# A change to a kernel

A Trainium2 kernel in raw Bass. Each change is traced through the code before it is run; then its result is given, and at the end why.

## The inputs

From the reference program:

~~~python
D_MODEL = 1024
BATCH = 1
SEQ = 256
DEPTH = 2
N_MEM = 256
EPS = 1e-6
A_WIDTH = D_MODEL // 2
A_CONV = 3
B_HEADS = 8
B_HEAD_DIM = D_MODEL // (2 * B_HEADS)
DILATED_PATTERN = ((128, 1), (512, 4), (2048, 16))
C_HEADS = 8
C_HEAD_DIM = D_MODEL // C_HEADS
C_CONV = 4
C_CHUNK = 64
X_HEADS = 4
X_HEAD_DIM = 64
D_FF = 2816
N_EXPERTS = 8
TOP_K = 2
D_FF_EXPERT = D_FF // 2
N_EVEN = (DEPTH + 1) // 2
N_ODD = DEPTH // 2
N_META = 16
BLOCK = 128
D_INNER = 2 * D_MODEL
SSD_HEAD_DIM = 64
SSD_HEADS = D_INNER // SSD_HEAD_DIM
SSD_GROUPS = 8
SSD_HEADS_PER_GROUP = SSD_HEADS // SSD_GROUPS
SSD_STATE = 128
CONV_WIDTH = 4
CONV_DIM = D_INNER + 2 * SSD_GROUPS * SSD_STATE
ATTN_HEAD_DIM = 64
ATTN_Q_HEADS = D_MODEL // ATTN_HEAD_DIM
ATTN_KV_HEADS = ATTN_Q_HEADS // 4
ATTN_REP = ATTN_Q_HEADS // ATTN_KV_HEADS
D_ATTN = ATTN_Q_HEADS * ATTN_HEAD_DIM
D_KV = ATTN_KV_HEADS * ATTN_HEAD_DIM
WINDOW = 128
ROPE_THETA = 10000.0
N_BRANCH = 2
D_FF_2 = 4 * D_MODEL
def setup_inputs(seed=0):
    out = dict(first_inputs(seed))
    for name, value in second_inputs(seed + 1).items():
        if name != "x":
            out[name + "_2"] = value
    return out
def setup_inputs(seed=0):
    import zlib
    import numpy as np
    out = dict(_drawn_inputs(seed))
    spreads = {}
    factors = {'norm_xattn': 8.0,
     'ev_k_norm': 2.894,
     'xa_q_norm': 2.935,
     'norm1_g_2': 3.955,
     'b_gate_2': 8.0,
     'conv_b_2': 8.0,
     'd_skip_2': 64.0,
     'ssd_norm_g_2': 5.996,
     'q_norm_g_2': 8.0,
     'k_norm_g_2': 8.0,
     'sinks_2': 26.243,
     'norm2_g_2': 2.953}
    for name, (base, spread) in spreads.items():
        noise = np.random.default_rng([zlib.crc32(name.encode()), seed]).standard_normal(out[name].shape)
        drawn = base * np.exp(spread * noise) if base else spread * noise
        out[name] = jnp.asarray(drawn.astype(out[name].dtype))
    for name, factor in factors.items():
        out[name] = (out[name] * factor).astype(out[name].dtype)
    return out
~~~

## The kernel

This version passes the check below. Parts that the changes do not touch are left out, as marked.

~~~python
from contextlib import ExitStack
import numpy as np
import concourse.bass as bass
from concourse import mybir
F32 = mybir.dt.float32
F32R = mybir.dt.float32r
U32 = mybir.dt.uint32
ALU = mybir.AluOpType
ACT = mybir.ActivationFunctionType
AX_X = mybir.AxisListType.X
P = 128
D = 1024
KD = D // P
SEQ = 256
EPS = 1e-6
# ... lines 16 to 19 left out
A_CONV = 3
D_FF = 2816
N_EXPERTS = 8
D_FFE = D_FF // 2
# ... lines 24 to 28 left out
N_META = 16
L2 = SEQ + N_META
# ... lines 31 to 34 left out
FF2 = 4 * D
CONV2 = 4
# ... lines 37 to 39 left out
SLOT = 2048
# ... lines 41 to 57 left out
        self.name, self.iters, self.slots, self.units, self.unit0 = name, iters, slots, units, unit0
        self.parts, self.part_end, self.last_part, self.first_used = 0, [], [0] * len(slots), []
        seen = set()
        for unit in units:
# ... lines 62 to 71 left out
    plan, order = {}, []
# ... lines 73 to 109 left out
        plan[name] = segs
# ... lines 111 to 114 left out
    for seg in order:
        looped = seg.iters > 1
        assert not looped or len(seg.slots) % RING == 0
        seg.unit_base, seg.part_base, seg.slot_base = units_before, parts_before, slots_before
        n, nu, npart = len(seg.slots), len(seg.units), seg.parts
        seg.ring = [(position + j) % RING for j in range(n)]
# ... lines 121 to 126 left out
        seg.dram_base = slots_before - reread
# ... lines 128 to 130 left out
        seen = list(fills)
        seg.full0, seg.full_step, seg.ring_free0, seg.split_free0 = [], [], [], []
# ... lines 133 to 157 left out
    for seg, after in zip(order, order[1:] + [None]):
        seg.after = after
        seg.split_cols = list(seg.slots)
# ... lines 161 to 167 left out
        s.ring, s.buf, s.full_step, s.split_cols = seg.ring, seg.buf, seg.full_step, seg.split_cols
# ... lines 169 to 171 left out
        s.unit_base = seg.unit_base + done * len(seg.units)
        s.part_base = seg.part_base + done * seg.parts
        s.slot_base = seg.slot_base + done * len(seg.slots)
        s.dram_base = seg.dram_base + done * len(seg.slots)
    a.after, b.after = b, seg.after
# ... lines 177 to 192 left out
    at, out = 0, {}
# ... lines 194 to 199 left out
        self.sem, self.base = sem, 0
    def at(self, n):
        return self.base + n
    def close(self, n):
        self.base += n
class Steps:
    def __init__(self, sem):
        self.sem, self.count = sem, 0
    def mark(self, ins):
        self.count += 1
        ins.then_inc(self.sem, 1)
        return self.count
    def link(self, eng, ins):
        eng.wait_ge(self.sem, self.mark(ins))
# ... lines 214 to 217 left out
        self.plan, self.order, self.n_slots = plan_stream()
# ... lines 219 to 224 left out
        self.part_done = self.sem("part_done")
        self.rounded = self.sem("slot_rounded")
        self.split = self.sem("slot_split")
        self.unit_free = self.sem("unit_free")
# ... lines 229 to 237 left out
        self.dve_steps = Steps(self.sem("dve_step"))
# ... lines 239 to 244 left out
        first = nc.lookup_mloc(self.router).addr + 4 * KD * N_EXPERTS
# ... lines 246 to 255 left out
        self.rstd = sb("rstd", [P, L2])
# ... lines 257 to 264 left out
        self.wh = [self.w_high[:, b, SHIFT:SHIFT + SLOT] for b in range(SPLITS)]
        self.wl = [self.w_low[:, b, SHIFT:SHIFT + SLOT] for b in range(SPLITS)]
# ... lines 267 to 269 left out
        self.ps = ctx.enter_context(nc.psum_tensor("ps", [P, 8, 512], F32))
    def sem(self, name):
        return self.ctx.enter_context(self.nc.semaphore(name))
    def counted(self, name):
        if name not in self.counts:
            self.counts[name] = Counted(self.sem(name))
        return self.counts[name]
    def par(self, name, first=0, n=1):
        at = self.par_at[name][0] + first
        return self.params[:, at:at + n]
    def par_dyn(self, name, first):
        return self.params[:, bass.ds(self.par_at[name][0] + first, 1)]
    def con(self, name, first=0, n=None, rows=P):
        at, size = self.con_at[name]
        return self.consts[0:rows, at + first:at + first + (size if n is None else n)]
# ... lines 285 to 303 left out
    def halves(self, T):
        v = self.act[:, 0:2 * KD * T].rearrange("p (i k t) -> p i k t", i=2, t=T)
        return v[:, 0], v[:, 1]
    def stage_end(self):
        self.stages += 1
        goal = 3 * self.stages
        for start in (self.block.tensor, self.block.scalar, self.block.vector):
            @start
            def _(eng):
                eng.drain().then_inc(self.stage_done, 1)
                eng.wait_ge(self.stage_done, goal)
# ... lines 315 to 320 left out
def at_dyn(view, first, n):
    return view[:, first:first + n] if isinstance(first, int) else view[:, bass.ds(first, n)]
def round_slot(p, act, seg, j, i):
    s = seg.ring[j]
    cols = seg.split_cols[j]
    act.wait_ge(p.full[s], i * seg.full_step[j] + seg.full0[j])
    if seg.split_free0[j] > 0:
        act.wait_ge(p.part_done, i * seg.parts + seg.split_free0[j])
    act.activation(p.split_of(seg)[0][seg.buf[j]][:, 0:cols], p.ring[:, s, 0:cols], ACT.Copy).then_inc(p.rounded, 1)
def rest_slot(p, dve, seg, j, i):
    s = seg.ring[j]
    cols = seg.split_cols[j]
    dve.wait_ge(p.rounded, i * len(seg.slots) + (seg.slot_base + j + 1))
    high, low = (half[seg.buf[j]][:, 0:cols] for half in p.split_of(seg))
    dve.tensor_tensor(low, p.ring[:, s, 0:cols], high.bitcast(F32),
                      ALU.subtract).then_inc(p.split, 1)
def next_slot(seg, j, i):
    if j + 1 < len(seg.slots):
        return seg, j + 1, i
    if seg.iters > 1:
        return seg, 0, i + 1
    return None if seg.after is None else (seg.after, 0, 0)
def same_buffers(seg, j, after):
# ... lines 344 to 358 stand in the diff
                        continue
                    number = seg.unit_base + j + 1
# ... lines 361 to 363 left out
                    for s in used:
                        b = seg.buf[s]
                        number = i * len(seg.slots) + (seg.slot_base + s + 1)
                        if s in seg.first_used[j]:
                            pe.wait_ge(p.rounded, number)
# ... lines 369 to 381 left out
                        mm.then_inc(p.part_done, 1)
            for i in range(seg.iters):
                body(i)
        pre_split = beside is not None and seg is p.plan[name][0]
# ... lines 386 to 392 stand in the diff
            beside()
        for unit_fn, split_fn, start in ((act_unit, round_slot, p.block.scalar), (dve_unit, rest_slot, p.block.vector)):
# ... lines 395 to 417 left out
def take_add(p, dst, T, per):
    def unit(dve, i, u, j, bank):
        out = at_dyn(dst, per * u, per)[:, :, 0:T]
        dve.tensor_tensor(out, bank, out, ALU.add).then_inc(p.unit_free, 1)
    return unit
# ... lines 423 to 429 stand in the diff
        act.activation(at_dyn(p.u, u, 1)[:, :, 0:T], at_dyn(src, u, 1)[:, :, 0:T], ACT.Square).then_inc(squares.sem, 1)
    def total():
        @p.block.gpsimd
        def _(pool):
            pool.wait_ge(squares.sem, squares.at(1))
            for k in range(1, KD - 1):
                pool.wait_ge(squares.sem, squares.at(k + 1))
                ins = pool.tensor_tensor(p.u[:, 0, 0:T], p.u[:, 0, 0:T], p.u[:, k, 0:T], ALU.add)
# ... lines 438 to 451 stand in the diff
    n = len(pairs)
    x_high, x_low = p.halves(T)
    sums, means, roots, normed, high, low = (p.counted(s) for s in ("sums_ready", "means_ready", "roots_ready", "normed", "high_ready", "low_ready"))
    @p.block.tensor
    def _(pe):
        keep_clock(p, pe, 19)
    @p.block.scalar
    def _(act):
        act.wait_ge(means.sem, means.at(1))
        act.activation(p.rstd[:, 0:T], p.rstd[:, 0:T], ACT.Sqrt).then_inc(roots.sem, 1)
        for c, ks in enumerate(pairs):
            act.wait_ge(normed.sem, normed.at(c + 1))
            act.activation(x_high[:, ks], p.u[:, ks, 0:T], ACT.Copy).then_inc(high.sem, 1)
    @p.block.vector
    def _(dve):
        dve.wait_ge(sums.sem, sums.at(1))
        dve.tensor_scalar(p.rstd[:, 0:T], p.ps[:, 7, 0:T], 1.0 / D, EPS, ALU.mult, ALU.add).then_inc(means.sem, 1)
        dve.wait_ge(roots.sem, roots.at(1))
        p.dve_steps.link(dve, dve.reciprocal(p.rstd[:, 0:T], p.rstd[:, 0:T]))
        for k in range(KD):
            ins = dve.scalar_tensor_tensor(p.u[:, k, 0:T], src[:, k, 0:T], p.par(gain, gain0 + k), p.rstd[:, 0:T], ALU.mult, ALU.mult)
            if k % 2:
                ins.then_inc(normed.sem, 1)
        for c, ks in enumerate(pairs):
            dve.wait_ge(high.sem, high.at(c + 1))
            dve.tensor_tensor(x_low[:, ks], p.u[:, ks, 0:T], x_high[:, ks].bitcast(F32), ALU.subtract).then_inc(low.sem, 1)
# ... lines 478 to 489 stand in the diff
        for c, chunk in enumerate(unit):
            for slot, k, col, xk, which in chunk[2 * part:2 * part + 2]:
                pe.matmul(p.ps[:, bank + c, 0:T], p.wh[b][:, col:col + P], x[0][:, xk, 0:T], start=(k == 0), stop=False)
    pe.wait_ge(p.split, seg.slot_base + s + 1)
    for c, chunk in enumerate(unit):
        for slot, k, col, xk, which in chunk:
            pe.matmul(p.ps[:, bank + c, 0:T], p.wl[b][:, col:col + P], x[0][:, xk, 0:T], start=False, stop=False)
    middle(pe)
    for part in range(KD // 2):
        pe.wait_ge(low.sem, low.at(part + 1 - KD // 2))
        for c, chunk in enumerate(unit):
# ... lines 501 to 503 left out
def unit_parts(p, pe, seg, bank, x, T, ready, done):
    unit = seg.units[0]
# ... lines 506 to 509 left out
    for part in range(KD // 2):
        ready(pe, part)
        for c, chunk in enumerate(unit):
# ... lines 513 to 517 left out
    for c, chunk in enumerate(unit):
        for slot, k, col, xk, which in chunk:
# ... lines 520 to 525 left out
    def _(pe):
        for g, (i, o, n, c0, m) in enumerate(groups):
            if g >= 4:
                pe.wait_ge(moved.sem, moved.at(g - 3))
            for c in range(m):
                mm = pe.transpose(p.ps[0:n, 4 + g % 4, c * P:(c + 1) * P], src[:, c0 + c, o:o + n], p.con("ident"))
            mm.then_inc(turned.sem, 1)
    @p.block.scalar
    def _(act):
        for g, (i, o, n, c0, m) in enumerate(groups):
            act.wait_ge(turned.sem, turned.at(g + 1))
            act.activation(dst[0:n, i, c0 * P:(c0 + m) * P], p.ps[0:n, 4 + g % 4, 0:m * P], ACT.Copy).then_inc(moved.sem, 1)
# ... lines 538 to 541 left out
    T = SEQ
    x_high, x_low = p.halves(T)
    sq = p.u[:, :, 0:T]
    turned, moved, squares, sums, means, roots, normed, high = (p.counted(s) for s in (
        "turned", "moved", "squares_ready", "sums_ready", "means_ready", "roots_ready", "normed", "high_ready"))
# ... lines 547 to 612 left out
    q, k, v, v_mem, v_tok, gains, q_scale, fill, conv, cat, at = work
# ... lines 614 to 616 left out
    T = SEQ
    seg = p.plan["open"][0]
    N = len(seg.units)
    mem_sq, at = p.area(at, KD, T)
    mem_n, at = p.area(at, 2, 2, T)
    sq = p.work[:, 0:8 * T].rearrange("p (b k t) -> p b k t", b=4, k=2)
    rstd = p.rstd[:, 0:T]
    squares, sums, means, roots, normed, high, low = (p.counted(s) for s in (
        "squares_ready", "sums_ready", "means_ready", "roots_ready", "normed", "high_ready", "low_ready"))
# ... lines 626 to 736 left out
def opening_attention(p, q, k, v_mem, v_tok, gains, q_scale, fill, conv, cat, split, at):
    T = SEQ
    seg, opened, after = p.plan["fill"][0], p.plan["open"][0], p.plan["ev_out"][0]
    HEADS = 2
    steps = [(hp, t) for hp in range(B_HEADS // HEADS) for t in range(2)]
    probs, at = p.area(at, 4, HEADS, T)
    turned_p, at = p.area(at, 3, HEADS * 2 * P)
    turned_p = turned_p.rearrange("p b (h n t) -> p b h n t", h=HEADS, n=2)
    small, at = p.area(at, 4, 4, HEADS)
    rows, at = p.area(at, T)
    rows = rows[0:16]
    picks = turned_p.rearrange("p b h n t -> p (b h n t)")[0:16, 0:16 * 64]
    sq = p.work[:, 0:8 * T].rearrange("p (b k t) -> p b k t", b=4, k=2)
    N, U = len(steps), len(seg.units)
# ... lines 751 to 753 left out
    high, v_turned, v_taken = p.counted("high_ready"), p.counted("v_turned"), p.counted("v_taken")
    sums, means, roots, inverse, spread, k_ok = (p.counted(s) for s in (
        "sums_ready", "means_ready", "roots_ready", "inverse_ready", "spread_ready", "keys_ready"))
    gated, first_tap, cat_high, cat_low, ready = (p.counted(s) for s in ("conv_product_ready", "first_tap_ready", "cat_high", "cat_low", "gains_ready"))
    PRE = 2
    gc, xc, padded = fill[:, 0:4], fill[:, 4:8], conv
# ... lines 760 to 765 left out
    def _(pool):
        pool.wait_ge(p.unit_free, seg.unit_base + 4)
        p.pool_steps.link(pool, pool.memset(padded[:, :, 0:A_CONV - 1], 0.0))
        pool.tensor_tensor(padded[:, :, A_CONV - 1:], gc, xc, ALU.mult).then_inc(gated.sem, 1)
# ... lines 770 to 816 left out
        for part in range(4):
# ... lines 818 to 824 left out
        for part in range(2):
# ... lines 826 to 849 left out
        unit_high(p, pe, after, 0, SCORE, split, T, part=slice(6, 8), begin=4)
# ... lines 851 to 917 left out
        mark, sem = p.dve_steps.mark, p.dve_steps.sem
# ... lines 919 to 1016 left out
def residual_high(p, act, seg, j, gain, g0, src=None):
    src = p.h1 if src is None else src
    T = src.shape[-1]
    high, squares = p.counted("residual_high"), p.counted("residual_squares")
    act.wait_ge(p.unit_free, seg.unit_base + j + 1)
    for c in (2 * j, 2 * j + 1):
        ins = act.activation(p.halves(T)[0][:, c], src[:, c, 0:T], ACT.Copy, scale=p.par(gain, g0 + c))
    ins.then_inc(high.sem, 1)
    act.activation(p.u[:, 2 * j:2 * j + 2, 0:T], src[:, 2 * j:2 * j + 2, 0:T], ACT.Square).then_inc(squares.sem, 1)
def residual_low(p, dve, j, gain, g0, src=None):
    src = p.h1 if src is None else src
    T = src.shape[-1]
    high, low = p.counted("residual_high"), p.counted("residual_low")
    dve.wait_ge(high.sem, high.at(j + 1))
    x_high, x_low = p.halves(T)
    for c in (2 * j, 2 * j + 1):
        ins = dve.scalar_tensor_tensor(x_low[:, c], src[:, c, 0:T], p.par(gain, g0 + c), x_high[:, c].bitcast(F32), ALU.mult, ALU.subtract)
# ... lines 1034 to 1037 left out
def cross_attention(p, layer, late=None):
    T, X = SEQ, X_HEADS
    q_seg, o_seg = p.plan[f"xa_q{layer}"][0], p.plan[f"xa_o{layer}"][0]
    at = p.a0 + 12032
    q, at = p.area(at, 2, T)
    q_sq, at = p.area(at, 2, T)
    probs, at = p.area(at, X, 2, T)
    turned_p, at = p.area(at, X, 2, T)
    out, at = p.split_area(at, 2, T)
    small, at = p.area(at, 5, X, 2)
    q_scale, at = p.area(at, 2, X)
    spare, at = p.area(at, 4)
# ... lines 1050 to 1215 left out
    def _(act):
        act.wait_ge(means.sem, means.at(1))
        act.activation(r, r, ACT.Sqrt).then_inc(roots.sem, 1)
    @p.block.vector
    def _(dve):
        dve.wait_ge(sums.sem, sums.at(1))
        dve.tensor_scalar(r, p.ps[:, ROWS_BANK, 0:SEQ], 1.0 / D, EPS, ALU.mult, ALU.add).then_inc(means.sem, 1)
        dve.wait_ge(roots.sem, roots.at(1))
        dve.reciprocal(r, r).then_inc(inverse.sem, 1)
        dve.wait_ge(inverse.sem, inverse.at(1))
# ... lines 1226 to 1247 left out
def hidden_low(p, chunks, per):
    low = p.counted("low_ready")
    def before(pe, i, j, n):
        if i == 0 and j == 0 and n % per == 0:
            pe.wait_ge(low.sem, low.at((n - chunks) // per + 1))
    return before
def dense_ffn(p):
    T, kt = SEQ, D_FF // P
    hidden, at = p.split_area(p.a0, kt, T)
# ... lines 1257 to 1260 left out
    act_part, dve_part, act_late, dve_late = gated_hidden(p, gate, silu, prod, first.unit_base, lambda part, u, j: at_dyn(hidden[part], u, 1)[:, 0])
    gemm(p, "ff_gu", [p.halves(T)], T, lambda act, i, u, j, bank: act_part(act, u, j), lambda dve, i, u, j, bank: dve_part(dve, u, u, j, bank),
         [(s, kt) for s in ("gate_scaled", "gate_ready", "product_ready", "high_ready", "low_ready")],
         lead_parts=(lambda pe, part: residual_parts(p, pe, part), lambda pe: row_sums(p, pe)), beside=lambda: row_roots(p),
         act_late=act_late, dve_late=dve_late)
    for name in ("sums_ready", "means_ready", "roots_ready", "inverse_ready"):
        p.counted(name).close(1)
    square, total = unit_squares(p, p.h1, p.plan["ff_down"][0], T)
    gemm(p, "ff_down", [hidden], T, act_unit=square, dve_unit=take_add(p, p.h1, T, 1), before=hidden_low(p, kt, 1))
    total()
def conv_silu(p, name, dst, T, weights, w0, n_chunks, bias, b0, units, at):
# ... lines 1272 to 1284 stand in the diff
                ins = act.activation(acc[:, b + c], bank[:, c], ACT.Copy, scale=w)
            else:
                ins = act.activation(acc[:, b + c], bank[:, c], ACT.Identity, scale=w, bias=p.par_dyn(bias, 2 * u + (b0 + c)))
        ins.then_inc(p.unit_free, 1)
    def act_late(act, u, j):
        b = 2 * (j % 2)
        act.wait_ge(step.sem, 6 * u + step.at(6))
        act.activation(at_dyn(dst, 2 * u, 2)[:, :, 0:T], acc[:, b:b + 2], ACT.Silu).then_inc(conved.sem, 1)
    def dve_unit(dve, i, u, j, bank):
        b = 2 * (j % 2)
        dve.wait_ge(p.unit_free, u + (unit_base + 1))
        for t in range(3):
            for c in range(2):
                if t:
# ... lines 1299 to 1305 stand in the diff
    x = norm(p, p.h1, "norm_mix", KD, T)
    (x,) = x
# ... lines 1308 to 1319 left out
    padded, _ = p.area(p.a0 + 24 * T + 3 * M * n, 4, T + 3)
    acc, _ = p.area(p.a0 + 24 * T + 2 * M * n, 4, T)
    pair, at_t = p.area(at, 2, H, 2)
# ... lines 1323 to 1330 left out
    sq = p.work[:, 0:8 * T].rearrange("p (b c t) -> p b c t", b=4, c=2)
# ... lines 1332 to 1336 left out
    S, _ = p.area(at_s, H, n)
# ... lines 1338 to 1349 left out
    U = len(seg.units)
    CONV, LAST = 12, U - 1
# ... lines 1352 to 1617 left out
        def square(j):
            if j >= 4:
                act.wait_ge(ssk_ok.sem, ssk_ok.at(1))
            act.wait_ge(conved.sem, conved.at(j + 1))
            act.activation(sq[:, j % 4], raw[:, 2 * j:2 * j + 2], ACT.Square).then_inc(squared.sem, 1)
# ... lines 1623 to 1886 left out
    def _(dve):
        link = p.dve_steps.link
        dve.wait_ge(ready.sem, ready.at(1))
        link(dve, dve.tensor_scalar(t[0], bank, bias, None, ALU.add))
        link(dve, dve.tensor_scalar(t[1], t[0], -1.0, None, ALU.mult))
        dve.tensor_tensor(t[1], t[0], t[1], ALU.min).then_inc(args.sem, 1)
        dve.wait_ge(tables.sem, tables.at(1))
        dve.tensor_scalar(t[2], t[1], 1.0, None, ALU.add).then_inc(args.sem, 1)
# ... lines 1895 to 1904 left out
    def _(act):
        act.wait_ge(ready.sem, ready.at(1))
        act.activation(na, a_log, ACT.Exp)
        act.wait_ge(args.sem, args.at(1))
        act.activation(t[1], t[1], ACT.Exp).then_inc(tables.sem, 1)
        act.wait_ge(args.sem, args.at(2))
        act.activation(t[3], t[2], ACT.Ln).then_inc(tables.sem, 1)
# ... lines 1912 to 1915 left out
def expert_areas(p):
# ... lines 1917 to 1919 left out
    hidden, at = p.split_area(at, D_FFE // P, P)
# ... lines 1921 to 1926 left out
TOKEN_GROUPS = ((0, 0, 0, 4), (0, 1, 0, 5), (1, 0, 0, 2), (1, 1, 0, 3), (0, 0, 4, 6), (0, 1, 4, 7), (1, 0, 4, 4), (1, 1, 4, 5))
def token_copies(p, act, u):
    h_tok = expert_areas(p)[0]
    turned, moved = p.counted("turned"), p.counted("moved")
    for g in ((), (), (0, 1), (2, 3, 4, 5, 6, 7))[u]:
        half, t, c0, bank = TOKEN_GROUPS[g]
        act.wait_ge(turned.sem, turned.at(g + 1))
        act.activation(h_tok[half][:, t, c0 * P:(c0 + 4) * P], p.ps[:, bank, :], ACT.Copy).then_inc(moved.sem, 1)
def moe(p):
# ... lines 1936 to 1942 stand in the diff
    silu, at = p.area(at, 2, 256)
    ohT = p.arena_r[:, at:at + 2 * T].rearrange("p (e t) -> p e t", t=T)
# ... lines 1945 to 1960 left out
    spare, at = p.area(at, 4)
    assert at <= p.third
    by_choice = lambda v: v.rearrange("p (t c) e -> p t c e", c=2)
    logits, masked, counted, totals_in, tokens, sums, means, roots, gaps, exps, weighed, placed = (p.counted(s) for s in (
        "logits_ready", "choice_ready", "ranks_ready", "totals_taken", "turned", "sums_ready", "means_ready", "roots_ready", "logit_gaps_ready",
        "router_exp_ready", "weights_ready", "slots_ready"))
    moved, gathered, x_high, x_low, rows_raw, rows_ok = (p.counted(s) for s in (
# ... lines 1968 to 1983 left out
    def _(pool):
        pool.wait_ge(p.params_loaded, 16)
        cleared = p.counted("corner_cleared")
        pool.wait_ge(cleared.sem, cleared.at(0))
        pool.tensor_tensor(p.router[:], p.par("router", 0, KD * E).rearrange("p (k e) -> p k e", e=E),
                           p.par("norm_ffn", KD, KD)[:, :, None].to_broadcast([P, KD, E]), ALU.mult).then_inc(router_ok.sem, 1)
    @p.block.tensor
    def _(pe):
# ... lines 1992 to 2177 left out
        evicted(N - 1, 6)
        for s in range(4):
# ... lines 2180 to 2190 stand in the diff
            act.wait_ge(p.part_done, seg.part_base + TILE_SLOTS * t + j + 1)
        def gate(t, u):
# ... lines 2193 to 2196 left out
            act.activation(silu[:, u % 2, 0:n], p.ps[:, u % 2, 0:n], ACT.Silu, scale=rows_of(t)[:, 0:1]).then_inc(gated.sem, 1)
        def hidden_high(t, u):
            c = width(u) // P
            act.wait_ge(turned.sem, turned.at(6 * t + u + 1))
            act.activation(hidden[0][:, 2 * u:2 * u + c], p.ps[:, 6 + u % 2, 0:c * P].rearrange("p (c t) -> p c t", t=P), ACT.Copy).then_inc(high.sem, 1)
# ... lines 2202 to 2225 left out
        for t in range(N):
            q, e = t // 2, t % 2
            for j in range(TILE_SLOTS):
# ... lines 2229 to 2246 left out
                if 1 <= n <= LAST - 3:
                    round_slot(p, act, *next_slot(seg, n + 1, 0))
# ... lines 2249 to 2256 stand in the diff
        link = p.dve_steps.link
        def gate(t, u):
# ... lines 2259 to 2261 left out
        def hidden_low(t, u):
            c = width(u) // P
            dve.wait_ge(high.sem, high.at(6 * t + u + 1))
            cs = slice(2 * u, 2 * u + c)
            dve.tensor_tensor(hidden[1][:, cs], p.ps[:, 6 + u % 2, 0:c * P].rearrange("p (c t) -> p c t", t=P), hidden[0][:, cs].bitcast(F32),
                              ALU.subtract).then_inc(low.sem, 1)
        def output_low(t):
            dve.wait_ge(y_ok.sem, y_ok.at(t + 1))
            halves = lambda v: v[:, t % 2].rearrange("p (b d) -> p b d", b=2)
# ... lines 2271 to 2347 left out
        for t in range(N):
            q, e = t // 2, t % 2
            for j in range(TILE_SLOTS):
# ... lines 2351 to 2370 left out
                if 1 <= n <= LAST - 3:
                    rest_slot(p, dve, *next_slot(seg, n + 1, 0))
                if (t, j) in later:
                    later[t, j]()
# ... lines 2375 to 2386 stand in the diff
    if j >= 18:
        return "gate", j - 14
    g = (j - 2) // 2
# ... lines 2390 to 2403 stand in the diff
    dt, acum = rows[0:H, 0], rows[0:H, 1]
    tmp, _ = p.area(at_q + 8 * T + 16, 5, T)
    t = [tmp[0:H, 0], dt, tmp[0:H, 1], tmp[0:H, 2], tmp[0:H, 3]]
    na = tmp[0:H, 4, 0:1]
    def small_rows(pe):
# ... lines 2409 to 2412 left out
    def decays():
        softplus.extend(softplus_rows(p, p.ps[0:H, 7, 0:T], p.par("dt_bias", l)[0:H], p.par("a_log", l)[0:H], t, na))
    def decay_sums(dve):
        p.dve_steps.link(dve, dve.tensor_scalar(t[0], dt, na, -1.0, ALU.mult, ALU.mult))
# ... lines 2417 to 2423 stand in the diff
    rest.unit0 = middle.unit0 + middle.iters * len(rest.units)
    earlier, last = split_segment(rest, 1)
# ... lines 2426 to 2431 stand in the diff
    e0 = early[:, 6 * H:6 * H + H * N_META].rearrange("p (h t) -> p h t", t=N_META)
    ddec0 = early[:, 6 * H + H * N_META:7 * H + H * N_META]
    tri = early[:, 7 * H + H * N_META:]
    M, W, A_META, COLS = N_META, SSD_R * SSD_P, 5, 6
# ... lines 2436 to 2443 left out
    mix_seg, seen = p.plan[f"mix{l}"][0], []
# ... lines 2445 to 2453 left out
    def take_meta(dve, g, j):
# ... lines 2455 to 2458 left out
        src = heads(p.ps[0:M, A_META, 0:W])
        ins = dve.tensor_tensor(heads(xdec0[0:M]), src, wide(ddec0[0:M, hs]), ALU.mult)
        if not skip:
            dve.tensor_tensor(heads(xdt0[0:M]), src, wide(cols[0:M, 0, 0, hs]), ALU.mult)
            cb = p.ps[0:M, A_META, 3 * P:3 * P + M][:, None, :].to_broadcast([M, SSD_R, M])
            ins = dve.tensor_tensor(mt0[0:M], e0[0:M, hs], cb, ALU.mult)
        ins.then_inc(meta_taken.sem, 1)
    def before(pe, i, j, n):
        seen.append(n)
        unit = (seen.count(0) + 1) / 2
        if n == 0 and unit == LAST_UNIT - 3:
            pe.wait_ge(acum_ok.sem, acum_ok.at(1))
            for ci, (o, m) in enumerate(CHUNKS2):
                pe.transpose(p.ps[0:m, COLS, ci * 64:ci * 64 + H], dt[:, o:o + m], p.con("ident", n=H, rows=H))
# ... lines 2473 to 2478 left out
    def act_late(act, u, j):
# ... lines 2480 to 2486 left out
    def dve_unit(dve, i, u, j, bank):
# ... lines 2488 to 2503 left out
        if u == 5:
# ... lines 2505 to 2511 stand in the diff
    y_split, _ = p.split_area(p.a0 + 16 * T, 16, S)
# ... lines 2513 to 2518 left out
    split, _ = p.split_area(p.a0 + 16 * T, 8, S)
# ... lines 2520 to 2522 left out
def unit_high(p, pe, seg, j, bank, x, T, first=0, part=slice(None), cs=(0, 1), apart=True, begin=0):
    unit = seg.units[j]
# ... lines 2525 to 2547 left out
def mix(p, l, x, xs, rows, q, kv, gates, y_split, v_tok, k_turned, q_scale, skip, at, spare, early):
    T, S = L2, L2 - skip
    H, R, G, W = SSD_HEADS, SSD_R, SSD_GROUPS, SSD_R * SSD_P
    seg = p.plan[f"mix{l}"][0]
    N, M = len(seg.units), N_META
# ... lines 2553 to 2579 left out
    A_FULL, A_META, Y, ST = 4, 5, 6, 7
# ... lines 2581 to 2616 left out
        def pair(i):
            if i == 0:
                return kv[:, 0:2], turned, 0
            return q[:, 2 * i - 2:2 * i, skip:T], turned[:, :, 0:S], skip
# ... lines 2621 to 2971 left out
def attention_down(p, l, q, kv, k_turned, v_tok, q_scale, skip, x, gates, S, at):
# ... lines 2973 to 2983 left out
    N, U = len(steps), len(seg.units)
# ... lines 2985 to 3165 left out
    def _(pe):
        x = p.halves(S)
        pe.wait_ge(moved.sem, moved.base)
        unit_high(p, pe, down, 0, bank(0), x, S, part=slice(6, 8))
        unit_low(p, pe, down, 0, bank(0), x, S)
        for j in range(1, N):
            unit_high(p, pe, down, j, bank(j), x, S)
            unit_low(p, pe, down, j, bank(j), x, S)
        pe.wait_ge(low.sem, low.at(N - 1))
        unit_high(p, pe, out, 0, bank(0), split, S, part=slice(0, 6))
        pe.wait_ge(low.sem, low.at(N))
        unit_high(p, pe, out, 0, bank(0), split, S, part=slice(6, 8))
        unit_low(p, pe, out, 0, bank(0), split, S)
        for j in range(1, N):
            unit_high(p, pe, out, j, bank(j), split, S)
            unit_low(p, pe, out, j, bank(j), split, S)
    @p.block.scalar
    def _(act):
        for j in range(N):
            round_slot(p, act, *next_slot(down, j, 0))
            act.wait_ge(merged.sem, merged.at(j + 1))
            act.activation(split[0][:, 2 * j:2 * j + 2], gates[:, 2 * j:2 * j + 2], ACT.Copy).then_inc(high.sem, 1)
        for j in range(N):
            round_slot(p, act, *next_slot(out, j, 0))
            if j:
                residual_high(p, act, out, j - 1, "norm2", KD * l, h)
        residual_high(p, act, out, N - 1, "norm2", KD * l, h)
# ... lines 3193 to 3213 left out
    def _(pool):
        total = p.u[:, 0:2, 0:S]
        pool.wait_ge(squares.sem, squares.at(1))
        for j in range(1, N):
            pool.wait_ge(squares.sem, squares.at(j + 1))
            ins = pool.tensor_tensor(total, total, p.u[:, 2 * j:2 * j + 2, 0:S], ALU.add)
            if j < N - 1:
                p.pool_steps.link(pool, ins)
        ins.then_inc(summed.sem, 1)
# ... lines 3223 to 3225 left out
def mlp_two(p, l):
# ... lines 3227 to 3245 left out
    def act_unit(act, i, u, j, bank):
# ... lines 3247 to 3250 left out
    def dve_unit(dve, i, u, j, bank):
# ... lines 3252 to 3256 left out
    gemm(p, f"up{l}", [p.halves(T)], T, act_unit, dve_unit, [("squares_ready", 16), ("high_ready", 16), ("low_ready", 16)], before=before,
         lead_parts=(lambda pe, part: residual_parts(p, pe, part), lambda pe: None),
         pair=lambda j: 1 - j % 2)
    @p.block.vector
    def _(dve):
        dve.wait_ge(sums.sem, sums.at(1))
        dve.tensor_scalar(r2, p.ps[:, 7, 0:T], 1.0 / D, EPS, ALU.mult, ALU.add).then_inc(means.sem, 1)
        dve.wait_ge(means.sem, means.at(1))
        p.dve_steps.link(dve, dve.reciprocal(r2, r2))
    def dve_down(dve, i, u, j, bank):
        out = at_dyn(h, u, 1)[:, :, 0:T]
        dve.tensor_tensor(back[:, j % 2], bank[:, 0], r2, ALU.mult).then_inc(scaled.sem, 1)
        dve.wait_ge(scaled.sem, u + scaled.at(1))
# ... lines 3270 to 3279 stand in the diff
        p.gc_rows = nc.dram_tensor("gc_rows", (2 * C_HEADS, DELTA_CHUNK), F32).ap()
        p.key_rows = [nc.dram_tensor(f"key_rows{l}", (KV_HEADS, L2), F32).ap() for l in range(2)]
# ... lines 3282 to 3286 left out
        conv, _ = p.area(p.a0, 4, SEQ + A_CONV - 1)
# ... lines 3288 to 3306 left out
        def _(sp):
# ... lines 3308 to 3324 left out
            for seg in p.order[1:]:
                def body(i):
                    n = len(seg.slots)
                    for j, cols in enumerate(seg.slots):
# ... lines 3329 to 3336 left out
                        if seg.ring_free0[j] > 0:
                            sp.wait_ge(p.split, i * n + seg.ring_free0[j])
                        index = expert * TILE_SLOTS + (seg.dram_base + part) if overflow else i * n + (seg.dram_base + j)
                        src = weights[index] if isinstance(index, int) else weights[bass.ds(index, 1)].rearrange("a p c -> (a p) c")
                        sp.dma_start(p.ring[:, s, 0:cols], src[:, 0:cols]).then_inc(p.full[s], 16)
                repeat(sp, seg.iters, body)
        opening(p, tok_in, mem_in, meta_tok, (mem_x0, mem_x1), memory,
# ... lines 3344 to 3357 stand in the diff
        def _(sp):
            sp.wait_ge(p.stage_done, 3 * p.stages)
            sp.dma_start(out[0].rearrange("(i p) d -> p i d", p=P), res).then_inc(p.stored, 16)
            sp.wait_ge(p.stored, 16)
# ... lines 3362 to 3514 left out
~~~

## The check

Each version is built for the chip and then run in the instruction-level simulator with its race detector on. The run must end, and the outputs must be finite and agree with the reference within bounds. A version can fail by a data race, a semaphore race, a deadlock, NaN or inf, wrong values, a read of memory that it has not written, or a refusal by the build. The simulator fills memory that was never written with NaN and refuses most reads of bytes that still belong to an earlier tile.

## Change 1, to the kernel above

~~~diff
--- before.py
+++ after.py
@@ -344,15 +344,16 @@
     several = len(seg.slots) == 1 and seg.parts > 1
     return several or seg.buf[j] == after[0].buf[after[1]]
 def gemm(p, name, xs, T, act_unit=None, dve_unit=None, signals=(), pair=lambda j: j % 2, before=None,
-         act_late=None, dve_late=None, beside=None, first=0, lead=None, lead_parts=None, late_across=False):
+         act_late=None, dve_late=None, beside=None, first=0, lead=None, lead_parts=None, late_across=False, led=1):
     for seg in p.plan[name]:
         nu = len(seg.units)
         @p.block.tensor
         def _(pe):
             def body(i):
                 for j, unit in enumerate(seg.units):
-                    if lead is not None and seg is p.plan[name][0] and i == 0 and j == 0:
-                        unit_lead(p, pe, seg, 2 * pair(0), xs[0], T, lead)
+                    if lead is not None and seg is p.plan[name][0] and i == 0 and j < led:
+                        if j == led - 1:
+                            unit_lead(p, pe, seg, 2 * pair(j), xs[0], T, lead, j)
                         continue
                     if lead_parts is not None and seg is p.plan[name][0] and i == 0 and j == 0:
                         unit_parts(p, pe, seg, 2 * pair(0), xs[0], T, *lead_parts)
@@ -386,7 +387,7 @@
         if pre_split:
             assert seg.iters == 1
             after = next_slot(seg, 0, 0)
-            for split_fn, start in ((round_slot, p.block.scalar), (rest_slot, p.block.vector)):
+            for split_fn, start in ((round_slot, p.block.scalar), (rest_slot, p.block.vector))[0:0 if led > 1 else 2]:
                 @start
                 def _(eng):
                     split_fn(p, eng, *after)
@@ -423,7 +424,77 @@
 def keep_clock(p, pe, n, bank=6):
     for _ in range(n):
         pe.matmul(p.ps[:, bank, 0:P], p.con("ones"), p.con("ones"), start=True, stop=True)
-def unit_squares(p, src, seg, T):
+def raw_high(p, act, src, gain, g0, c):
+    scale = p.par(gain, g0 + c) if isinstance(c, int) else p.par_dyn(gain, c + g0)
+    act.activation(at_dyn(p.halves(L2)[0], c, 1), at_dyn(src, c, 1), ACT.Copy, scale=scale).then_inc(p.counted("residual_high").sem, 1)
+def raw_low(p, dve, src, gain, g0, c):
+    high, low = p.counted("residual_high"), p.counted("residual_low")
+    x_high, x_low = p.halves(L2)
+    scale = p.par(gain, g0 + c) if isinstance(c, int) else p.par_dyn(gain, c + g0)
+    dve.wait_ge(high.sem, c + high.at(1))
+    dve.scalar_tensor_tensor(at_dyn(x_low, c, 1), at_dyn(src, c, 1), scale, at_dyn(x_high, c, 1).bitcast(F32), ALU.mult, ALU.subtract).then_inc(low.sem, 1)
+def raw_unit(p, pe, seg, x, T, sums, first):
+    unit = seg.units[0]
+    (s,) = seg.first_used[0]
+    b = seg.buf[s]
+    high, low = p.counted("residual_high"), p.counted("residual_low")
+    pe.wait_ge(p.unit_free, seg.unit_base - 1)
+    pe.wait_ge(p.rounded, seg.slot_base + s + 1)
+    def part(n, half, ready):
+        pe.wait_ge(ready.sem, ready.at(2 * n + 2))
+        for c, chunk in enumerate(unit):
+            for slot, k, col, xk, which in chunk[2 * n:2 * n + 2]:
+                pe.matmul(p.ps[:, c, 0:T], p.wh[b][:, col:col + P], x[half][:, xk, 0:T], start=(k == 0 and half == 0), stop=False)
+    for n in range(first):
+        part(n, 0, high)
+    sums(pe)
+    for n in range(min(first, 3)):
+        part(n, 1, low)
+    for n in range(first, 4):
+        part(n, 0, high)
+    for n in range(min(first, 3), 4):
+        part(n, 1, low)
+    pe.wait_ge(p.split, seg.slot_base + s + 1)
+    for c, chunk in enumerate(unit):
+        for slot, k, col, xk, which in chunk:
+            mm = pe.matmul(p.ps[:, c, 0:T], p.wl[b][:, col:col + P], x[0][:, xk, 0:T], start=False, stop=(k == KD - 1))
+    mm.then_inc(p.part_done, 1)
+def norm_behind(p, src, gain, gain0, T, seg, bank, lows, scale_first):
+    pairs = [slice(k, k + 2) for k in range(0, KD, 2)]
+    n = len(pairs)
+    x_high, x_low = p.halves(T)
+    r = p.rstd[:, 0:T]
+    sums, means, roots, normed, high, low = (p.counted(s) for s in ("sums_ready", "means_ready", "roots_ready", "normed", "high_ready", "low_ready"))
+    after = next_slot(seg, 0, 0)
+    @p.block.scalar
+    def _(act):
+        act.wait_ge(means.sem, means.at(1))
+        act.activation(r, r, ACT.Sqrt).then_inc(roots.sem, 1)
+        round_slot(p, act, *after)
+        act.wait_ge(p.part_done, seg.part_base + 1)
+        for c, ks in enumerate(pairs):
+            act.wait_ge(normed.sem, normed.at(c + 1))
+            act.activation(x_high[:, ks], p.u[:, ks, 0:T], ACT.Copy).then_inc(high.sem, 1)
+    @p.block.vector
+    def _(dve):
+        dve.wait_ge(sums.sem, sums.at(1))
+        dve.tensor_scalar(r, p.ps[:, bank, 0:T], 1.0 / D, EPS, ALU.mult, ALU.add).then_inc(means.sem, 1)
+        lows(dve)
+        dve.wait_ge(roots.sem, roots.at(1))
+        p.dve_steps.link(dve, dve.reciprocal(r, r))
+        for k in range(KD):
+            ins = dve.scalar_tensor_tensor(p.u[:, k, 0:T], src[:, k, 0:T], p.par(gain, gain0 + k), r, ALU.mult, ALU.mult)
+            if k % 2:
+                ins.then_inc(normed.sem, 1)
+        scale_first(dve)
+        rest_slot(p, dve, *after)
+        for c, ks in enumerate(pairs):
+            dve.wait_ge(high.sem, high.at(c + 1))
+            dve.tensor_tensor(x_low[:, ks], p.u[:, ks, 0:T], x_high[:, ks].bitcast(F32), ALU.subtract).then_inc(low.sem, 1)
+    for s, m in ((sums, 1), (means, 1), (roots, 1), (normed, n), (high, n), (low, n)):
+        s.close(m)
+    return [(x_high, x_low)]
+def unit_squares(p, src, seg, T, apart=False):
     squares, summed = p.counted("squares_ready"), p.counted("sums_taken")
     def act_unit(act, i, u, j, bank):
         act.wait_ge(p.unit_free, u + (seg.unit_base + 1))
@@ -438,14 +509,17 @@
                 if k < KD - 2:
                     p.pool_steps.link(pool, ins)
             ins.then_inc(summed.sem, 1)
-        @p.block.tensor
-        def _(pe):
-            pe.wait_ge(summed.sem, summed.at(1))
-            pe.matmul(p.ps[:, 7, 0:T], p.con("ones"), p.u[:, 0, 0:T], start=True, stop=False)
-            pe.wait_ge(squares.sem, squares.at(KD))
-            pe.matmul(p.ps[:, 7, 0:T], p.con("ones"), p.u[:, KD - 1, 0:T], start=False, stop=True).then_inc(p.counted("sums_ready").sem, 1)
+        in_one, last_square = summed.at(1), squares.at(KD)
+        def product(pe, bank=7):
+            pe.wait_ge(summed.sem, in_one)
+            pe.matmul(p.ps[:, bank, 0:T], p.con("ones"), p.u[:, 0, 0:T], start=True, stop=False)
+            pe.wait_ge(squares.sem, last_square)
+            pe.matmul(p.ps[:, bank, 0:T], p.con("ones"), p.u[:, KD - 1, 0:T], start=False, stop=True).then_inc(p.counted("sums_ready").sem, 1)
+        if not apart:
+            p.block.tensor(product)
         squares.close(KD)
         summed.close(1)
+        return product
     return act_unit, total
 def norm(p, src, gain, gain0, T):
     pairs = [slice(k, k + 2) for k in range(0, KD, 2)]
@@ -478,12 +552,12 @@
     for s, m in ((sums, 1), (means, 1), (roots, 1), (normed, n), (high, n), (low, n)):
         s.close(m)
     return [(x_high, x_low)]
-def unit_lead(p, pe, seg, bank, x, T, middle):
-    unit = seg.units[0]
-    (s,) = seg.first_used[0]
+def unit_lead(p, pe, seg, bank, x, T, middle, j=0):
+    unit = seg.units[j]
+    (s,) = seg.first_used[j]
     b = seg.buf[s]
     high, low = p.counted("high_ready"), p.counted("low_ready")
-    pe.wait_ge(p.unit_free, seg.unit_base - 1)
+    pe.wait_ge(p.unit_free, seg.unit_base + j - 1)
     pe.wait_ge(p.rounded, seg.slot_base + s + 1)
     for part in range(KD // 2):
         pe.wait_ge(high.sem, high.at(part + 1 - KD // 2))
@@ -1272,13 +1346,23 @@
     padded, at = p.area(at, 4, T + 3)
     acc, at = p.area(at, 4, T)
     step, conved = p.counted("conv_step"), p.counted("conv_done")
-    unit_base = p.plan[name][0].unit_base
+    first = p.plan[name][0]
+    unit_base = first.unit_base
+    scaled = []
     @p.block.vector
     def _(dve):
         p.dve_steps.link(dve, dve.memset(padded[:, :, 0:3], 0.0))
+    def scale_first(dve):
+        r = p.rstd[:, 0:T][:, None, :].to_broadcast([P, 2, T])
+        dve.wait_ge(p.part_done, first.part_base + 1)
+        scaled.append(p.dve_steps.mark(dve.tensor_tensor(padded[:, 0:2, 3:3 + T], p.ps[:, 0:2, 0:T], r, ALU.mult)))
     def act_unit(act, i, u, j, bank):
         b = 2 * (j % 2)
-        act.activation(padded[:, b:b + 2, 3:3 + T], bank, ACT.Copy)
+        if isinstance(u, int) and u == 0:
+            act.wait_ge(p.dve_steps.sem, scaled[0])
+            bank = padded[:, 0:2, 3:3 + T]
+        else:
+            act.activation(padded[:, b:b + 2, 3:3 + T], bank, ACT.Copy)
         for c in range(2):
             w = p.par_dyn(weights, 2 * u + (w0 + 3 * n_chunks + c))
             if bias is None:
@@ -1299,7 +1383,7 @@
                     dve.wait_ge(step.sem, 6 * u + step.at(2 * t + c - 1))
                 w = p.par_dyn(weights, 2 * u + (w0 + t * n_chunks + c))
                 dve.scalar_tensor_tensor(acc[:, b + c], padded[:, b + c, t:t + T], w, acc[:, b + c], ALU.mult, ALU.add).then_inc(step.sem, 1)
-    return dict(act_unit=act_unit, dve_unit=dve_unit, signals=[("conv_step", 6 * units), ("conv_done", units)], act_late=act_late)
+    return dict(act_unit=act_unit, dve_unit=dve_unit, signals=[("conv_step", 6 * units), ("conv_done", units)], act_late=act_late, scale_first=scale_first)
 def layer_odd(p):
     T, H, M, n = SEQ, C_HEADS, 2 * C_HEADS, DELTA_CHUNK
     L, G = DELTA_LEVELS, 4
@@ -1936,7 +2020,7 @@
     T, E, N = SEQ, N_EXPERTS, EXPERT_TILES
     seg, before = p.plan["moe"][0], p.plan["xa_o1"][0]
     PAIRS = -(-N // 2)
-    LAST, LAST_BANKS = len(seg.slots), (4, 5, 6, 0)
+    LAST, LAST_BANKS = len(seg.slots), (4, 5, 6, 7)
     h_tok, xg1, hidden, y, oh = expert_areas(p)
     xg = [p.halves(SEQ), xg1]
     hid, at = p.area(0, 3, 256)
@@ -2180,11 +2264,6 @@
             back(s, 0, 1)
             back(s, 1, 0)
             back(s, 1, 1).then_inc(scattered.sem, 1)
-        for s in range(4):
-            pe.wait_ge(raw_sq.sem, raw_sq.at(s + 1))
-            for c in (2 * s, 2 * s + 1):
-                mm = pe.matmul(p.ps[:, 7, 0:L2], p.con("ones"), sq[:, c], start=(c == 0), stop=(c == KD - 1))
-        mm.then_inc(p.counted("sums_ready").sem, 1)
     @p.block.scalar
     def _(act):
         def finished(t, j):
@@ -2249,8 +2328,12 @@
                 if n == LAST - 1:
                     output_high(N - 1)
         round_slot(p, act, *next_slot(seg, LAST - 1, 0))
+        act.activation(spare[0:1, 3:4], p.con("ones", n=1, rows=1), ACT.Sqrt)
         for s in range(4):
             act.wait_ge(added.sem, added.at(4 * PAIRS - 3 + s))
+            for c in (2 * s, 2 * s + 1):
+                raw_high(p, act, p.h, "norm1", 0, c)
+        for s in range(4):
             act.activation(sq[:, 2 * s:2 * s + 2], p.h[:, 2 * s:2 * s + 2], ACT.Square).then_inc(raw_sq.sem, 1)
     @p.block.vector
     def _(dve):
@@ -2375,12 +2458,25 @@
         output_low(N - 1)
         for s in range(4):
             add_back(PAIRS - 1, s, LAST_BANKS[s])
+        for c in range(6):
+            raw_low(p, dve, p.h, "norm1", 0, c)
         rest_slot(p, dve, *next_slot(seg, LAST - 1, 0))
+    squares_at = [raw_sq.at(s + 1) for s in range(4)]
+    def squares_sum(pe, bank):
+        for s in range(4):
+            pe.wait_ge(raw_sq.sem, squares_at[s])
+            for c in (2 * s, 2 * s + 1):
+                mm = pe.matmul(p.ps[:, bank, 0:L2], p.con("ones"), sq[:, c], start=(c == 0), stop=(c == KD - 1))
+        mm.then_inc(p.counted("sums_ready").sem, 1)
+    def last_lows(dve):
+        for c in range(6, KD):
+            raw_low(p, dve, p.h, "norm1", 0, c)
     for c, m in ((logits, 1), (masked, 1), (counted, 2), (totals_in, 1), (tokens, 8), (moved, 8), (sums, 1), (means, 1), (roots, 1), (gaps, 1),
                  (exps, 1), (weighed, 2), (placed, PAIRS), (gathered, 8 * PAIRS), (x_high, 4 * PAIRS), (x_low, 4 * PAIRS), (rows_raw, PAIRS),
                  (rows_ok, PAIRS), (gated, 6 * N), (turned, 6 * N), (high, 6 * N), (low, 6 * N), (back_raw, PAIRS), (back_ok, PAIRS),
                  (y_ok, N), (scattered, 4 * PAIRS), (added, 4 * PAIRS), (router_ok, 1), (raw_sq, 4)):
         c.close(m)
+    return squares_sum, last_lows, 4
 def mix_unit(j):
     if j < 2:
         return "kv", j
@@ -2390,14 +2486,13 @@
     if j % 2:
         return "z", g
     return ("q", g) if g < 4 else ("gate", g - 4)
-def layer_two(p, l):
+def layer_two(p, l, opened):
     T = L2
     skip = N_META if l == 1 else 0
     S = T - skip
     xs, at = p.area(p.a0, 32, T)
     rows, at = p.area(at, 2, T)
     at_q = at
-    x = norm(p, p.h, "norm1", KD * l, T)
     small_ok = p.counted("small_ready")
     acum_ok = p.counted("acum_ready")
     H = SSD_HEADS
@@ -2417,7 +2512,6 @@
         for o, n in CHUNKS2:
             ins = dve.tensor_tensor_scan(acum[:, o:o + n], t[0][:, o:o + n], t[0][:, o:o + n], 0.0, ALU.add, ALU.bypass)
         ins.then_inc(acum_ok.sem, 1)
-    conv = conv_silu(p, f"xbc{l}", xs, T, "conv_w", l * CONV2 * 32, 32, "conv_b", l * 32, 16, at_q)
     first_round, rest = split_segment(p.plan[f"xbc{l}"][0], 1)
     rest.unit0 = len(rest.units)
     middle, rest = split_segment(rest, rest.iters - 2)
@@ -2426,6 +2520,14 @@
     earlier.unit0, last.unit0 = rest.unit0, rest.unit0 + len(rest.units)
     middle.after = earlier
     p.plan[f"xbc{l}"] = [first_round, middle, earlier, last]
+    sums_of, lows, sums_bank = opened
+    @p.block.tensor
+    def _(pe):
+        raw_unit(p, pe, first_round, p.halves(T), T, lambda pe: sums_of(pe, sums_bank), 4 if l == 0 else 3)
+    conv = conv_silu(p, f"xbc{l}", xs, T, "conv_w", l * CONV2 * 32, 32, "conv_b", l * 32, 16, at_q)
+    x = norm_behind(p, p.h, "norm1", KD * l, T, first_round, sums_bank, lows, conv.pop("scale_first"))
+    for name in ("residual_high", "residual_low"):
+        p.counted(name).close(KD)
     LAST_UNIT = last.unit0 + len(last.units) - 1
     early, _ = p.area(at_q + 2920, 3 * 2 * H + H * N_META + H + P)
     cols = early[:, 0:6 * H].rearrange("p (n s h) -> p n s h", n=3, s=2)
@@ -2505,7 +2607,7 @@
             softplus[1](dve)
         if u == 7:
             decay_sums(dve)
-    gemm(p, f"xbc{l}", x, T, late_across=True, **{**conv, "act_late": act_late, "dve_unit": dve_unit}, beside=decays, lead=small_rows, before=before)
+    gemm(p, f"xbc{l}", x, T, late_across=True, **{**conv, "act_late": act_late, "dve_unit": dve_unit}, beside=decays, lead=small_rows, before=before, led=2)
     q, at = p.area(p.a0 + 48 * T, 8, T)
     kv, at = p.area(at, 4, T)
     gates, at = p.area(at, 16, S)
@@ -3270,10 +3372,17 @@
         dve.tensor_tensor(out[:, 0], back[:, j % 2], out[:, 0], ALU.add).then_inc(p.unit_free, 1)
     for c in (summed, sums, means):
         c.close(1)
-    square, total = unit_squares(p, h, down, T) if l == 0 else (None, p.stage_end)
-    gemm(p, f"down{l}", [hidden], T, act_unit=square, dve_unit=dve_down, signals=[("gate_scaled", KD)], before=hidden_low(p, FF2 // P, 2),
-         pair=lambda j: 1 - j % 2)
-    total()
+    options = dict(dve_unit=dve_down, signals=[("gate_scaled", KD)], before=hidden_low(p, FF2 // P, 2))
+    if l == 1:
+        gemm(p, "down1", [hidden], T, pair=lambda j: 1 - j % 2, **options)
+        p.stage_end()
+        return None
+    square, total = unit_squares(p, h, down, T, apart=True)
+    def act_down(act, i, u, j, bank):
+        square(act, i, u, j, bank)
+        raw_high(p, act, h, "norm1", KD, u)
+    gemm(p, "down0", [hidden], T, act_unit=act_down, dve_late=lambda dve, u, j: raw_low(p, dve, h, "norm1", KD, u), pair=lambda j: 1 + j % 2, **options)
+    return total(), lambda dve: None, 7
 def build(nc, weights, params, consts, x, mem, meta, out):
     with ExitStack() as ctx:
         p = Program(nc, ctx)
@@ -3344,14 +3453,15 @@
                 (q, k, v, v_mem, v_tok, gains, q_scale, fill, conv, cat, at))
         stages = [
             lambda: cross_attention(p, 0), lambda: dense_ffn(p),
-            lambda: layer_odd(p), lambda: cross_attention(p, 1, lambda act, u: token_copies(p, act, u)), lambda: moe(p),
+            lambda: layer_odd(p), lambda: cross_attention(p, 1, lambda act, u: token_copies(p, act, u)),
         ]
         for stage in stages:
             stage()
+        opened = moe(p)
         p.a0 = 0
         for layer in range(2):
-            layer_two(p, layer)
-            mlp_two(p, layer)
+            layer_two(p, layer, opened)
+            opened = mlp_two(p, layer)
         res, _ = p.area(0, 2, D)
         to_tokens(p, p.h, KD, ((N_META, P), (N_META + P, P)), res)
         @p.block.sync
~~~

### Trace

1. Hunks in order.
- `gemm`: new `led`. Units `j < led` skip the ordinary body, and `unit_lead` runs for `j == led - 1`. The pre-split pair is not emitted when `led > 1`.
- New helpers `raw_high`, `raw_low`, `raw_unit`, `norm_behind`: halves(L2), banks 0 and 1, `residual_high`/`residual_low`, `p.rstd`, `p.u`.
- `unit_squares`: `apart`, and returns the product.
- `unit_lead`: index `j`.
- `conv_silu`: `scale_first` writes `padded[:, 0:2]`; ACT unit 0 reads it.
- `moe`: `LAST_BANKS` 0 becomes 7; the square sums move to bank 4 inside the next stage; raw halves and a Sqrt table warm-up are added.
- `layer_two`: raw unit, then `norm_behind`, `led=2`.
- `mlp_two`: down0 banks are 2*(1+j%2) = 2 and 4, with raw halves per unit.
- `build`: `opened` is passed on.

2. Are banks 0 and 1 free for `raw_unit`? After moe, the first matmul waits `residual_high` at 2. ACT issues those increments after `added` at 4*PAIRS-3, which follows every gate read of `p.ps[:, u % 2]`. The last scatter no longer uses bank 0. After down0, units sit in banks 2 and 4, and the last pair part needs high 8, hence unit 7 freed. The part-0 matmul comes earlier, but banks 0 and 1 were last used by the up segment, which drained before `raw_unit` passes its `unit_free` wait. This closes on `pair=lambda j: 1 + j % 2`.

3. Is sum bank 4 free after moe? `squares_sum` waits `raw_sq` 1. ACT reaches its first Square only after all four `added` waits, so the DVE read of bank 4 is over. For layer 1 the bank is 7, as before. `small_rows` later writes bank 7 from inside `unit_lead`, after `high` waits that follow the means read. Closed.

4. Is the PE/DVE order free of a cycle in layer 0? PE: high parts 0-3 (high 2, 4, 6, 8), squares, low parts 0-2 (low 6), then low part 3 (low 8). DVE: lows 0-5, `rest_slot` for slot 0, memset, wait sums, means, lows 6 and 7. The sums do not need lows 6 and 7, so DVE proceeds. PE then waits `p.split` for slot 0, already issued. In layer 1 `first` is 3: high 6, then the sums, which need pool and ACT squares only. No cycle.

5. Counter bases. `raw_unit` uses `ready.at(2 * n + 2)` before `p.counted(name).close(KD)`; `raw_low` in `lows(dve)` is also traced before that close. `squares_at` is a list of numbers taken before `(raw_sq, 4)` closes. `in_one` and `last_square` are likewise captured early. The close of the previous residual counts is in left-out lines. The visible bases agree.

6. Can x_high be overwritten while the raw unit reads it? ACT runs `act.wait_ge(p.part_done, seg.part_base + 1)` before the first Copy into `x_high`, and `x_low` follows `high`. The last raw matmul carries `mm.then_inc(p.part_done, 1)`, and the Trainium skill's TensorE page states that matmuls complete in program order. Closed.

7. Does `scale_first` read ready data? DVE waits `part_done` for the raw unit, and `rstd` was linked after `reciprocal`. Only one tensor input is in PSUM, which is legal on VectorE. ACT waits `scaled[0]` before reading `padded`, and only then increments `unit_free`, so unit 2 cannot overwrite banks 0 and 1 early. The affine conv applied to the scaled product equals the old value: gain*h times W, then times rstd per column. Closed.

8. The memset of `padded[:, :, 0:3]` now precedes the sums wait on DVE. At layer 0 it lies from word 34*272 = 9248. PE may still be reading moe's `sq`; where `sq` lies is left out. For layer 1 the final `dve_down` follows all reads of `hidden`, so that case closes. The layer 0 case stays open.

9. Unit 1: bank 2*pair(1) = 2, slot 1. Rounding of slot 1 is emitted in `norm_behind` (`after = next_slot(seg, 0, 0)`), and the old emission is suppressed by `[0:0 if led > 1 else 2]`, so it occurs once. `unit_free` wait is unit_base + 0, satisfied by everything earlier. Closed.

10. What did unit 1 do in the ordinary body that it no longer does? `gemm` called `before`, and the `continue` now skips it. The callback counts its own calls: `seen.append(n)`, `unit = (seen.count(0) + 1) / 2`. Before the change unit 0 was skipped, and the formula gives label 1 on the first n = 0 call. The division by two fits two such calls per unit, one per chunk: unit 1 gives 1 and 1.5, unit 2 gives 2 and 2.5, unit 12 starts at count 23, label 12, and unit 15 gives 15 and 15.5.

11. Does that count trace real units? With 16 units, `LAST_UNIT` is 15; the printed test `unit == LAST_UNIT - 3` needs label 12, so all rounds must be traced singly (four rounds of four fits). After the change units 0 and 1 both skip `before`. Unit 2 starts at count 1, label 1; unit 12 gets 11; unit 13 gets 12; unit 15 gets 14 and 14.5. Labels 15 and 15.5 never occur. The formula line is unchanged in the diff.

12. Consequence. The decay-column transposes move from unit 12 to unit 13. That alone need not stop anything: PE unit 13 needs unit 11 freed, not unit 12. The following lines of `before`, which issue the meta-token products taken by `take_meta` from bank 5, are left out. Those products need C of the first group (xs chunk 24, made by unit 12) convolved, so they belong at the last units. Any of them keyed to `LAST_UNIT` is never issued, and the wait in front of `meta_taken` would then never be met. If all are keyed at 14 or lower, they are merely one unit late.

13. Down0: `raw_high` with dynamic `u` uses `par_dyn` and `at_dyn`; halves(L2) was last read by the up matmuls, which precede the first down `unit_free`. `raw_low` waits `c + high.at(1)`, incremented by ACT for the same unit. Closed.

14. Weighing. The banks, halves and counters of the raw unit close. The stale numbering in `before` is the one definite mismatch: one label short with `led=2`. Its likeliest effect is that a meta product is never issued and an engine waits for ever; it is not proven, since the deciding lines are left out. The early memset is a lesser possible race. The forecast is a hang, with a real chance of passing.

Verdict before the run: it deadlocks (chance of passing: 46 in 100).

### Result

The version deadlocked.

~~~text
DeadlockException: Deadlock detected!
simulate(): machine quiescent with 15 timeline(s) still parked — deadlock:
  Core 0: ACT waits for DVE, DVE waits for PE, PE waits for ACT.
  The program has branches, so an instruction said to be still to come may never run.
  Core 0: ACT is stuck at I-15752 (Activation, kernel.py:2555): meta_operands_taken (Sem237) is 0 and must be >= 1. 
~~~

## Trying a fix

Steps 10 and 11 found it: with `led=2` the count in `before` labels each unit one short. `meta_operands_taken` at 0 fits: likely DVE's first `take_meta` waits for a PE product. The formula must regain the two skipped calls of unit 1.

~~~diff
--- before.py
+++ after.py
@@ -2568,5 +2568,5 @@
     def before(pe, i, j, n):
         seen.append(n)
-        unit = (seen.count(0) + 1) / 2
+        unit = (seen.count(0) + 3) / 2
         if n == 0 and unit == LAST_UNIT - 3:
             pe.wait_ge(acum_ok.sem, acum_ok.at(1))
~~~

Unit 2 now gets labels 2 and 2.5, unit 12 gets 12 and unit 15 gets 15 and 15.5, so each transpose and meta product returns to its former unit. Label 1 should carry no work, since the printed test starts at `LAST_UNIT - 3`. No count or space changes. The remaining risk is the early memset of `padded` or another overlap in the new opening, which the hang may have hidden; a pass is more likely. Chance of passing: 85 in 100.

The patched version passed the check.

The pass confirms that restoring the unit numbers in `before` ends the hang (the patched version was not run on a chip). It cures the fault: the work goes back to its former units, with no wait added and no part of the change given up. The try's reading of DVE's first `take_meta` guessed at left-out lines and said so; the run does not tell a late product from one never issued. No other printed place counts calls this way.

## Why change 1 failed

A number inferred from calls holds only while the skipped calls match its offset. The rule comes from `seen.append(n)` and the formula under it. The old `+ 1` was right because `gemm` then skipped only unit 0, so callback and true unit agreed. `act_late` and `dve_unit` receive `u` itself and did not shift. By the reported cycle a chip should hang as well (not run): it is a cycle of waits between the engines. The instructions that close it stand in left-out lines, so its exact links are not shown.

The trace in hindsight. The forecast was right, and steps 10 and 11 decided it; both hold. Step 12 rested on left-out lines. Its "never issued" is one reading, and its alternative, "merely one unit late", was treated as harmless without testing whether lateness closes a cycle through ACT. The result fits either reading. Step 8's open doubt about the memset of `padded[:, :, 0:3]` concerns lines that the patched version keeps. The simulator raised nothing there, which settles nothing about the chip.

To carry over. When a change makes a loop skip one more unit, look for callbacks that infer the unit from how often they were called. Recompute their numbers for the first and last units against consumers that use the true index, and treat work issued a unit late as a possible wait cycle.
